# A change to a kernel

A Trainium2 kernel in raw Bass. Each change is traced through the code before it is run; then its result is given, and at the end why.

## The inputs

From the reference program:

~~~python
D_MODEL = 1024
BATCH = 1
SEQ = 512
DEPTH = 1
DEC_BATCH = 8
DEC_SEQ = 1
PAST_LEN = 2048
PAGE_SIZE = 128
MIX_WIDTH = D_MODEL
HEAD_DIM = 64
ATTN_WIDTH = MIX_WIDTH // 2
N_Q_HEADS = ATTN_WIDTH // HEAD_DIM
N_KV_HEADS = 2
GQA_GROUP = N_Q_HEADS // N_KV_HEADS
KV_WIDTH = N_KV_HEADS * HEAD_DIM
WINDOW = 128
GM_WIDTH = MIX_WIDTH - ATTN_WIDTH
GM_GROUPS = 4
GM_DIM = GM_WIDTH // GM_GROUPS
CHUNK = 128
D_FF = 2816
PLE_DIM = 256
IN_COLS = ATTN_WIDTH + 2 * KV_WIDTH + 2 * GM_WIDTH
SPLITS = (ATTN_WIDTH, ATTN_WIDTH + KV_WIDTH, ATTN_WIDTH + 2 * KV_WIDTH,
          ATTN_WIDTH + 2 * KV_WIDTH + GM_WIDTH)
RMS_EPS = 1e-6
LN_EPS = 1e-5
ATTN_SCALE = HEAD_DIM ** -0.5
kernel_name = "hymba_swa_sink_gmlp_macaron_step"
_drawn_inputs = setup_inputs
def setup_inputs(seed: int = 0) -> dict:
    key = jax.random.key(seed)
    ks = iter(jax.random.split(key, 40))
    f32 = jnp.float32
    L, D, F = DEPTH, D_MODEL, D_FF
    def nrm(shape, scale):
        return jax.random.normal(next(ks), shape, f32) * scale
    def gain(shape):
        return 1.0 + nrm(shape, 0.05)
    return {
        "x_prompt": nrm((BATCH, SEQ, D), 1.0),
        "x_sample": nrm((DEC_BATCH, DEC_SEQ, D), 1.0),
        "cache_k_win": nrm((L, DEC_BATCH, WINDOW, N_KV_HEADS, HEAD_DIM), 1.0),
        "cache_v_win": nrm((L, DEC_BATCH, WINDOW, N_KV_HEADS, HEAD_DIM), 1.0),
        "p_prompt": nrm((L, BATCH, SEQ, PLE_DIM), 1.0),
        "p_sample": nrm((L, DEC_BATCH, DEC_SEQ, PLE_DIM), 1.0),
        "g_ffn1": gain((L, D)),
        "w1_ffn1": nrm((L, D, F), D ** -0.5),
        "w3_ffn1": nrm((L, D, F), D ** -0.5),
        "w2_ffn1": nrm((L, F, D), F ** -0.5),
        "g_mix": gain((L, D)),
        "w_in": nrm((L, D, IN_COLS), D ** -0.5),
        "b_in": nrm((L, IN_COLS), 0.02),
        "attn_sinks": nrm((L, N_Q_HEADS), 0.5),
        "gm_ln_g": gain((L, GM_WIDTH)),
        "gm_ln_b": nrm((L, GM_WIDTH), 0.02),
        "gm_w_s": nrm((L, GM_GROUPS, CHUNK, CHUNK), CHUNK ** -0.5),
        "gm_b_s": 1.0 + nrm((L, GM_GROUPS, CHUNK), 0.1),
        "w_out": nrm((L, MIX_WIDTH, D), MIX_WIDTH ** -0.5),
        "b_out": nrm((L, D), 0.02),
        "g_ffn2": gain((L, D)),
        "w1_ffn2": nrm((L, D, F), D ** -0.5),
        "w3_ffn2": nrm((L, D, F), D ** -0.5),
        "w2_ffn2": nrm((L, F, D), F ** -0.5),
        "g_ple": gain((L, D)),
        "w_ple_gate": nrm((L, D, D), D ** -0.5),
        "w_ple_proj": nrm((L, PLE_DIM, D), PLE_DIM ** -0.5),
        "g_final": gain((D,)),
    }
def setup_inputs(seed=0):
    import zlib
    import numpy as np
    out = dict(_drawn_inputs(seed))
    spreads = {}
    factors = {'attn_sinks': 8.0, 'gm_ln_b': 2.855, 'b_out': 3.337, 'g_ffn2': 3.458, 'g_ple': 169.957}
    for name, (base, spread) in spreads.items():
        noise = np.random.default_rng([zlib.crc32(name.encode()), seed]).standard_normal(out[name].shape)
        drawn = base * np.exp(spread * noise) if base else spread * noise
        out[name] = __import__('jax').numpy.asarray(drawn.astype(out[name].dtype))
    for name, factor in factors.items():
        out[name] = (out[name] * factor).astype(out[name].dtype)
    return out
~~~

## The kernel

This version passes the check below. Parts that the changes do not touch are left out, as marked.

~~~python
import collections
from contextlib import ExitStack
import concourse.bass as bass
from concourse import mybir
F32 = mybir.dt.float32
F32R = mybir.dt.float32r
I32 = mybir.dt.int32
ALU = mybir.AluOpType
ACT = mybir.ActivationFunctionType
AX_X = mybir.AxisListType.X
P = 128
D, FF, PLE = 1024, 2816, 256
TP, TS = 512, 8
T = TP + TS
HALF = T // 2
NB = TP // P
KD, KF, KP = D // P, FF // P, PLE // P
HD, NQ, NKV, GQ = 64, 8, 2, 4
GM, GG = 512, 4
# ... lines 20 to 24 left out
GELU_K = 0.044715 ** 0.5
# ... lines 26 to 34 left out
C_BOUT, C_Q, C_K, C_V, C_U, C_G, C_FIN, C_LNG, C_LNB, N_COLS = 32, 40, 44, 45, 46, 50, 54, 62, 66, 70
Q = HALF
N_IN = 14
SLOT_CELL = (1, 3, 5, 8, 10, 12)
MIX_SLOTS = (3, 2, 0, 1)
# ... lines 40 to 46 stand in the diff
STD_PAIR = (0, 1, 2, 0, 1, 2, 0, 3)
# ... lines 48 to 51 left out
N_STD = 8
# ... lines 53 to 64 left out
def ffn_steps():
    loads = ffn_loads()
    steps = []
    def prep(i):
# ... lines 69 to 73 left out
        if kind == "up":
            return [("w", "up", n) for n in arg[0]]
        return [("w", "down", arg[0], m) for m in arg[1]]
# ... lines 77 to 89 stand in the diff
        ahead = prep(i + 1)
        if kind == "up":
            for n in arg[0]:
                steps.append(("up", n))
# ... lines 94 to 134 left out
        else:
# ... lines 136 to 152 left out
            else:
                for r, m in enumerate(ms):
# ... lines 155 to 160 stand in the diff
    if s == 0:
# ... lines 162 to 179 left out
        for key in (last_keys(0) + [("out", m) for m in range(KD)] if s == 0 else last_keys(1)):
# ... lines 181 to 183 left out
    cell, slot, free, raw, index = {}, {}, {}, {}, {}
    def tile(key, s_, parts=1):
# ... lines 186 to 191 left out
        index[key] = len(index)
# ... lines 193 to 269 left out
    steps = []
# ... lines 271 to 280 left out
def hybrid_decoder_layer(nc, a, o):
    steps = mixer_steps()
    ffn = ffn_steps()
    done, cell, slot, free, raw, index = weight_plan(ffn)
    with ExitStack() as ctx:
        def sb(name, shape, dt=F32, scope=ctx):
            return scope.enter_context(nc.sbuf_tensor(name, shape, dt))
        def skip(scope, nbytes, name):
            sb(name, [P, nbytes // 4], scope=scope)
        def sem(name):
            return ctx.enter_context(nc.semaphore(name))
        x = sb("x", [P, KD, T])
# ... lines 293 to 300 stand in the diff
        cols = sb("cols", [P, N_COLS])
        cols_g = sb("cols_g", [P, N_COLS])
        var = sb("var", [P, 8])
        rs = sb("rs", [P, 8])
        rs_i = sb("rs_i", [P, 8], I32)
        rs_t = sb("rs_t", [P, 8])
        W_CELL, XO = 512 * 4, 7 * 4 * Q * 4
        with ExitStack() as s:
            wh = sb("w_hi", [P, 14, 512], F32R, s)
            with ExitStack() as under:
# ... lines 311 to 316 stand in the diff
            xo_lo = sb("xo_lo", [P, 7, 4, Q], F32R, s)
            h_hi = sb("h_hi", [P, KD, T], F32R, s)
            h_lo = sb("h_lo", [P, KD, T], F32R, s)
            abuf = sb("ab", [P, 2, 4, Q], scope=s)
            bbuf = sb("bb", [P, 4, Q], scope=s)
            snap = sb("snap", [P, 3, Q], scope=s)
        W_END = 28 * W_CELL + 2 * 4096
        with ExitStack() as s:
            skip(s, W_END, "skip_rows")
            x_rows = sb("x_rows", [P, NB, D], scope=s)
            sq_rows = sb("sq_rows", [P, 2, D], scope=s)
            xs_rows = sb("xs_rows", [P, D], scope=s)
            rows = sb("rows", [N_COLS, P], scope=s)
# ... lines 330 to 378 left out
        with ExitStack() as s:
# ... lines 380 to 382 left out
            p_t = sb("p_t", [P, KP, T], scope=s)
            p_hi = sb("p_hi", [P, KP, T], F32R, s)
            p_lo = sb("p_lo", [P, KP, T], F32R, s)
# ... lines 386 to 388 left out
            y = sb("y", [P, NB + 1, D], scope=s)
        xg = {0: (h_hi, h_lo), 1: (xb_hi, xb_lo), 2: (h_hi, h_lo), 3: (xb_hi, xb_lo)}
        ps = ctx.enter_context(nc.psum_tensor("ps", [P, 8, 512], F32))
        raw_in = [sem(f"raw_in{i}") for i in range(10)]
# ... lines 393 to 398 stand in the diff
        cols_turned, cols_ready = sem("cols_turned"), sem("cols_ready")
        x_turned = sem("x_turned")
        x_ready = sem("x_ready")
        xg_hi_ready, xg_lo_ready = sem("xg_hi_ready"), sem("xg_lo_ready")
        p_turned, p_ready = sem("p_turned"), sem("p_ready")
# ... lines 404 to 413 left out
        gate_made, x_added = sem("gate_made"), sem("x_added")
# ... lines 415 to 421 stand in the diff
        z_scaled, z_done = sem("z_scaled"), sem("z_done")
# ... lines 423 to 445 left out
        pple_hi, pple_lo, pp_made, pp_ready = sem("pple_hi"), sem("pple_lo"), sem("pp_made"), sem("pp_ready")
        z_ready, gate_ready, gated = sem("z_ready"), sem("gate_ready"), sem("gated")
        first_half = sem("first_half")
# ... lines 449 to 455 stand in the diff
        out_done = sem("out_done")
        def pair(i, width=HALF):
# ... lines 458 to 460 left out
        def halves(ap):
            return ap.rearrange("p (h t) -> p h t", h=2)
        def col(c):
            return cols[:, c:c + 1]
        def w_at(t, key):
            c = cell[key]
            width = 2 * len(CHUNKS[key[2]]) * P if key[0] == "down" else KD * P
            return t[:, c:c + 2, :].rearrange("p a c -> p (a c)")[:, 0:width]
# ... lines 469 to 471 left out
        def xo_at(t, op):
# ... lines 473 to 478 stand in the diff
            if c == 3:
# ... lines 480 to 490 stand in the diff
            elif key in down_index:
# ... lines 492 to 497 stand in the diff
                i = summed.index(key)
                eng.wait_ge(lo_in[i % 2], 16 * (i // 2 + 1))
# ... lines 500 to 504 left out
        w_dram = {n: a[n][0].rearrange("(k p) c -> p k c", p=P)
# ... lines 506 to 513 left out
        def _(sp_):
# ... lines 515 to 517 left out
            def load(key, src):
                slot_free(key)
                kn = src.shape[1]
                dst = w_at(w_raw, key).rearrange("p (k c) -> p k c", k=kn)
                sp_.dma_start(dst, src).then_inc(raw_in[slot[key]], 16)
# ... lines 523 to 536 left out
            def load_ffn(s, first=0):
                for kind, *arg in ffn_loads():
                    if kind == "unit":
                        load_unit(s, arg[0])
                    elif kind == "up":
                        for n in arg[0]:
                            if n >= first:
                                load(("up", s, n), w_dram[up_names[s][n % 2]][:, :, n // 2 * P:n // 2 * P + P])
                    else:
                        c, ms = arg
# ... lines 547 to 555 stand in the diff
                c0 = offset[name[0]] + (int(name[1]) * P if name[0] in "ug" else 0)
                if name[0] == "q":
                    j = int(name[1])
                    slot_free(key)
                    for c in range(NKV):
                        src = w_dram["w_in"][:, :, c * 256 + j * HD:c * 256 + (j + 1) * HD]
                        dst = w_at(w_raw, key).rearrange("p (k c d) -> p k c d", k=KD, c=NKV)[:, :, c, :]
                        sp_.dma_start(dst, src).then_inc(raw_in[slot[key]], 16)
# ... lines 564 to 597 left out
        def _(act):
            def split_hi(key):
                act.wait_ge(raw_in[slot[key]], raw[key])
                nc.scalar.activation(w_at(wh, key), w_at(w_raw, key), ACT.Copy).then_inc(w_hi_ready, 1)
                if key in summed:
                    act.wait_ge(w_hi_ready, index[key] + 1)
                    nc.scalar.activation(w_at(wl, key), w_at(wh, key).bitcast(F32), ACT.Copy,
                                         scale=-1.0).then_inc(w_negated, 1)
# ... lines 606 to 615 left out
            def ffn_stage(s):
                for kind, *arg in ffn:
                    if kind == "w":
                        split_hi(std_key(s, arg))
                    elif kind == "swi_a":
# ... lines 621 to 626 left out
                        nc.scalar.activation(tb, ta, ACT.Tanh, scale=0.5).then_inc(tanh_ready, 1)
# ... lines 628 to 641 stand in the diff
                        act.wait_ge(raw_in[3 * half], raw[("a11", s, j)])
                        act.wait_ge(raw_in[6 + half], raw[("a12", s, j)])
                        nc.scalar.activation(w_cells(wh, s, j, "a11", 2), w_cells(w_raw, s, j, "a11", 2),
                                             ACT.Copy).then_inc(unit_hi, 1)
                    elif kind == "w_hi_13":
                        j, = arg
                        act.wait_ge(w_summed, 4 * (N_UNIT * s + j) + 2)
                        nc.scalar.activation(w_cells(wh, s, j, "s1", 2), w_cells(w_raw, s, j, "s1", 2),
                                             ACT.Copy).then_inc(unit_hi, 1)
# ... lines 651 to 686 left out
                    elif kind == "h_hi":
                        p, = arg
                        k = 2 * p % KD
                        if p < 2:
                            act.wait_ge(unit_done, done[("up", s, N_STD - 1)])
                            act.wait_ge(h_ready, 13 * s + 2 * p + 2)
                        else:
                            act.wait_ge(h_ready, 13 * s + 4 + p - 1)
                            if p >= 4:
                                c = (0, 0, 0, 1, 1, 1, 2)[p - 4]
                                act.wait_ge(unit_done, done[("down", s, c, KD - 1)])
                        nc.scalar.activation(flat(h_hi[:, k:k + 2, :]), flat(abuf[:, p % 2, :, :]),
# ... lines 699 to 743 stand in the diff
# ... lines 744 to 761 left out
            for kind, *arg in steps:
# ... lines 763 to 855 left out
                elif kind == "s_take":
                    act.wait_ge(s_out, 1)
                    for c in range(NKV):
                        part = slice(c * HD, (c + 1) * HD)
                        nc.scalar.activation(mix_hi[part, 0:4, TP:T],
                                             s_o[part, :, c * GQ:(c + 1) * GQ].rearrange("p s j -> p j s"),
                                             ACT.Copy).then_inc(s_hi, 1)
            for m in range(KD):
                split_hi(mix_keys[N_IN + m + 3])
# ... lines 865 to 872 stand in the diff
            for m in range(N_WHOLE):
                if m:
                    for key in last_keys(1)[5 + m:6 + m]:
                        split_hi(key)
                    act.wait_ge(gated, m)
                act.wait_ge(z_ready, m + 1)
                nc.scalar.activation(tb, ta, ACT.Tanh, scale=0.5).then_inc(gate_ready, 1)
# ... lines 880 to 901 left out
            for h in range(2):
                nc.scalar.activation(y[0:TS, NB, h * 512:(h + 1) * 512], ps[0:TS, Y_BANKS[NB][h], :],
                                     ACT.Copy, scale=rs[0:TS, NB:NB + 1]).then_inc(y_ready[NB], 1)
# ... lines 905 to 911 left out
# ... lines 912 to 918 stand in the diff
                    i = summed.index(key)
                    pool.wait_ge(w_negated, i + 1)
                    if i > 1:
                        pool.wait_ge(lo_in[i % 2], 16 * (i // 2))
                    pool.dma_start(w_at(wl, key).rearrange("p (k c) -> p k c", k=KD),
                                   w_dram[up_names[s][n % 2]][:, :, n // 2 * P:n // 2 * P + P],
                                   accum_op=ALU.add).then_inc(lo_in[i % 2], 16)
                    return
                pool.wait_ge(w_hi_ready, index[key] + 1)
                nc.gpsimd.tensor_tensor(w_at(wl, key), w_at(w_raw, key), w_at(wh, key).bitcast(F32),
                                        ALU.subtract).then_inc(w_lo_ready, 1)
# ... lines 930 to 937 left out
            def ffn_stage(s):
                for kind, *arg in ffn:
                    if kind == "w":
                        split_lo(std_key(s, arg))
                    elif kind == "w_lo_22":
# ... lines 943 to 945 left out
# ... lines 946 to 951 stand in the diff
                        pool.wait_ge(h_hi_ready, 11 * s + p + 1)
                        nc.gpsimd.tensor_tensor(flat(h_lo[:, k:k + 2, :]), flat(abuf[:, p % 2, :, :]),
                                                flat(h_hi[:, k:k + 2, :]).bitcast(F32),
                                                ALU.subtract).then_inc(h_lo_ready, 1)
# ... lines 956 to 959 left out
            nc.gpsimd.memset(ident[:], 0.0).then_inc(consts_ready, 1)
            nc.gpsimd.memset(ones[:], 1.0).then_inc(consts_ready, 1)
            nc.gpsimd.memset(var[:], 1.0).then_inc(consts_ready, 1)
# ... lines 963 to 970 stand in the diff
# ... lines 971 to 1012 left out
        def _(dve):
            chain = [0]
            def link(ins):
                chain[0] += 1
                ins.then_inc(dve_step, 1)
                dve.wait_ge(dve_step, chain[0])
            def rsqrt():
                link(nc.vector.tensor_scalar(rs_i[:], var[:].bitcast(I32), 1, None, ALU.logical_shift_right))
                link(nc.vector.tensor_scalar(rs[:].bitcast(I32), rs_i[:], -1.0, RSQRT_SEED, ALU.mult, ALU.add))
                for _ in range(3):
# ... lines 1023 to 1025 left out
                    link(nc.vector.scalar_tensor_tensor(out=rs[:], in0=rs_t[:], scalar=1.5, in1=rs[:], op0=ALU.add,
                                                        op1=ALU.mult))
            def stat_rsqrt(stat):
                if stat:
# ... lines 1030 to 1036 stand in the diff
                                             ALU.mult, ALU.add))
                rsqrt()
            def stat_diag(stat):
                stat_rsqrt(stat)
                nc.vector.tensor_tensor(diag[:, 0:TP].rearrange("p (b t) -> p b t", t=P),
                                        ident[:].unsqueeze(1).broadcast_to([P, NB, P]),
                                        rs[:, 0:NB].unsqueeze(2).broadcast_to([P, NB, P]),
                                        ALU.mult).then_inc(diag_ready, 1)
                nc.vector.tensor_scalar(diag[0:TS, TP:T], ident[0:TS, 0:TS], rs[0:TS, NB:NB + 1], None,
                                        ALU.mult).then_inc(diag_ready, 1)
            def x_lo(stat, m):
                dve.wait_ge(xg_hi_ready, 8 * stat + m + 1)
                nc.vector.scalar_tensor_tensor(out=xg[stat][1][:, m, :], in0=x[:, m, :], scalar=col(8 * stat + m),
                                               in1=xg[stat][0][:, m, :].bitcast(F32),
                                               op0=ALU.mult, op1=ALU.subtract).then_inc(xg_lo_ready, 1)
            def take_turned(dst, p):
                nc.vector.tensor_copy(dst[:, 0:TP], ps[:, 2 * p, :])
                return nc.vector.tensor_copy(dst[:, TP:T], ps[:, 2 * p + 1, 0:TS])
            def ffn_stage(s):
                if s:
                    dve.wait_ge(out_done, 16 * 8)
                for kind, *arg in ffn:
# ... lines 1059 to 1087 left out
                    elif kind == "xn":
                        m, = arg
# ... lines 1090 to 1124 stand in the diff
                        j, = arg
# ... lines 1126 to 1157 left out
                    elif kind == "comb":
# ... lines 1159 to 1163 left out
                        if q == 11:
# ... lines 1165 to 1168 left out
                            ins = nc.vector.tensor_tensor(dst[:, 0, :], ps[:, b + 1, 0:Q], snap[:, 0, :], ALU.add)
                        elif q == 12:
                            dve.wait_ge(unit_done, done[("prod", s, j, 3)])
                            dve.wait_ge(snapped, 3 * g + 3)
                            ins = nc.vector.tensor_tensor(dst[:, 1, :], ps[:, b + 2, 0:Q], snap[:, 2, :], ALU.add)
                        else:
                            dve.wait_ge(unit_done, done[("prod", s, j, 7)])
                            dve.wait_ge(snapped, 3 * g + 2)
                            ins = nc.vector.tensor_tensor(dst[:, 3, :], ps[:, b, 0:Q], snap[:, 1, :], ALU.add)
# ... lines 1178 to 1201 left out
                    elif kind == "x_add":
# ... lines 1203 to 1209 left out
                        if c == 3:
                            x_lo(2 * s + 1, m)
                    elif kind == "p_turn" and s:
# ... lines 1213 to 1236 stand in the diff
            n_gelu = 0
            for kind, *arg in steps:
                if [kind, *arg] in (["gemm", 12, 7], ["gemm", 13, 6], ["out", 0, 6]):
                    key = first_out[arg[0] - 12 if kind == "gemm" else 2]
                    dve.wait_ge(w_hi_ready, index[key] + 1)
                    nc.vector.tensor_tensor(w_at(wl, key), w_at(w_raw, key), w_at(wh, key).bitcast(F32),
                                            ALU.subtract).then_inc(out_lo, 1)
# ... lines 1244 to 1412 left out
                elif kind == "s_lo":
                    for c in range(NKV):
                        part = slice(c * HD, (c + 1) * HD)
                        dve.wait_ge(s_hi, c + 1)
                        nc.vector.tensor_tensor(mix_lo[part, 0:4, TP:T],
                                                s_o[part, :, c * GQ:(c + 1) * GQ].rearrange("p s j -> p j s"),
                                                mix_hi[part, 0:4, TP:T].bitcast(F32), ALU.subtract).then_inc(s_lo, 1)
            for m in range(KD):
                dve.wait_ge(unit_done, done[("out", m)])
                nc.vector.scalar_tensor_tensor(out=halves(x[:, m, :]), in0=pair((m + 1) % 3), scalar=col(C_BOUT + m),
                                               in1=halves(x[:, m, :]), op0=ALU.add,
                                               op1=ALU.add).then_inc(x_ready, 1)
# ... lines 1425 to 1432 stand in the diff
                else:
                    dve.wait_ge(pp_made, 3 * (m // 4) + m % 4 + 1)
                nc.vector.tensor_copy(halves(pp[:, m, :]), pair(1 + m % 2)).then_inc(pp_ready, 1)
# ... lines 1436 to 1519 left out
        def _(pe):
# ... lines 1521 to 1546 left out
            def stat_out(stat):
                pe.wait_ge(diag_ready, 2 * (stat + 1))
                pe.matmul(ps[:, 6, :], ones[:], diag[:, 0:TP], start=True, stop=True)
                pe.matmul(ps[:, 7, 8:8 + TS], ones[0:TS, :], diag[0:TS, TP:T], start=True,
                          stop=True).then_inc(stat_spread, 1)
            def turn(dst, src, n=P):
                return pe.transpose(dst, src, ident[0:n, 0:n])
            def turn_tile(rows_, s_rows, c, p):
                for b in range(NB):
                    turn(ps[:, 2 * p, b * P:(b + 1) * P], rows_[:, b, c * P:(c + 1) * P])
                return turn(ps[:, 2 * p + 1, 0:TS], s_rows[0:TS, c * P:(c + 1) * P], TS)
            def product(s, j, r):
# ... lines 1559 to 1562 left out
                    pe.wait_ge(unit_lo22, g + 1)
# ... lines 1564 to 1570 stand in the diff
                    elif j == 1:
# ... lines 1572 to 1636 left out
            def ffn_stage(s, vectors=None):
                src = xg[2 * s]
                for kind, *arg in ffn:
                    if kind == "up":
                        n, = arg
                        ready, between = None, []
                        if n < 3:
                            if s:
                                pe.wait_ge(x_ready, 8 + 6 + n)
                            if n == 0:
                                ready = (xg_lo_ready, 16 * s)
# ... lines 1648 to 1654 stand in the diff
                            pe.wait_ge(ab_ready, 4 * s + 1)
# ... lines 1656 to 1670 left out
                    elif kind == "p_turn" and s:
# ... lines 1672 to 1675 left out
                            pe.wait_ge(x_ready, 16 + 4)
# ... lines 1677 to 1694 stand in the diff
# ... lines 1695 to 1952 left out
def kernel(**inputs):
# ... lines 1954 to 1958 left out
    arrays, ins, outs = {}, {}, {}
    for name in _INS:
        arr = _np.ascontiguousarray(inputs[name])
        arrays[f"in_{name}_dram"] = arr
        ins[name] = nc.dram_tensor(f"in_{name}_dram", arr.shape, _mybir.dt.from_np(arr.dtype),
# ... lines 1964 to 1969 left out
~~~

## The check

Each version is built for the chip and then run in the instruction-level simulator with its race detector on. The run must end, and the outputs must be finite and agree with the reference within bounds. A version can fail by a data race, a semaphore race, a deadlock, NaN or inf, wrong values, a read of memory that it has not written, or a refusal by the build. The simulator fills memory that was never written with NaN and refuses most reads of bytes that still belong to an earlier tile. The race detector takes semaphore waits and drains, with what follows from them, as order. Queue order serves between TensorE's matmuls and transposes, except in the row-tile case below; on another engine it does not order a compute instruction's write after an earlier compute instruction's read, whatever the distance. It also counts as data races, when nothing orders them, two engines on one PSUM bank and 32-partition quadrant, reads included; two matmuls from different row tiles of one tiling mode into one bank and quadrant; and two Pool instructions in which different Q7 cores both read or both write the same 16 partitions, the cores being counted from each operand's start partition. A wait on an engine's compute instruction covers its earlier compute instructions. Most reads of SBUF or PSUM bytes last written under another tensor's name are refused, padding included.

## Change 1, to the kernel above

~~~diff
--- before.py
+++ after.py
@@ -40,7 +40,11 @@
 LAST_SLOTS = (5, 0, 1, 2, 3, 4)
 CELL = {"a22": 0, "a11": 1, "a12": 2, "s1": 3, "s3": 4, "s2": 5, "s4": 6}
 B11, B21, B22, U1, T3, U2, T4 = range(7)
-XO_ORDER = (B11, U1, U2, B21, B22, T3, T4)
+X_BY_DVE = (0, 2, 3, 5)
+X_BY_ACT = (1, 4, 6, 7)
+XO_HI = (B21, B22, B11, U1, U2, T3, T4)
+XO_ADDED = (B21, B22, B11)
+XO_LO = (U1, U2, T3, T4)
 PRODUCT = {1: ("a11", B11, 0, True), 5: ("s1", U1, 2, True), 4: ("a22", T4, 0, False), 6: ("s2", U2, 0, False),
            2: ("a12", B21, 1, True), 3: ("s4", B22, 2, False), 7: ("s3", T3, 0, False)}
 UNIT_SIDE = (1, 0, 1, 0, 0, 1, 0, 1, 0, 1, 1, 0, 1, 0, 0, 1, 0, 1)
@@ -77,13 +81,15 @@
     side = {
         0: [("w", "up", 3), ("w", "up", 4)],
         1: [("w", "up", 5), ("swi_a", 0), ("xn", 0), ("xn", 1), ("xn", 2), ("xn", 3)],
-        2: [("w", "up", 6), ("swi_b", 0), ("xn", 4), ("xn", 5), ("xn", 6), ("xn", 7), ("xsum", 0), ("xsum", 1)],
-        3: [("w", "up", 7), ("swi_a", 1), ("xsum", 2), ("xsum", 3), ("xo_hi", 0), ("xo_hi", 1), ("xo_hi", 2)],
-        4: [("swi_b", 1), ("xo_lo", 0), ("xo_lo", 1), ("xo_hi", 3), ("xo_hi", 4)],
-        5: [("swi_a", 2), ("xo_hi", 5), ("xo_hi", 6), ("xo_lo", 2), ("xo_lo", 3), ("xo_lo", 4), ("xo_lo", 5)],
+        2: [("w", "up", 6), ("swi_b", 0), ("xn", 4), ("xn", 5), ("xn", 6), ("xn", 7), ("xo_hi", B21), ("xo_neg", B21),
+            ("xo_hi", B22), ("xo_neg", B22), ("xo_hi", B11), ("xo_neg", B11), ("xsum", 0), ("xsum", 1)],
+        3: [("w", "up", 7), ("swi_a", 1), ("xsum", 2), ("xsum", 3), ("xo_hi", U1), ("xo_hi", U2),
+            ("xo_add", B21), ("xo_add", B22), ("xo_add", B11)],
+        4: [("swi_b", 1), ("xo_lo", U1), ("xo_lo", U2)],
+        5: [("swi_a", 2), ("xo_hi", T3), ("xo_lo", T3)],
         6: [("w_sum13", 0), ("w_hi_a", 0), ("swi_b", 2), ("w_sum24", 0), ("w_hi_13", 0), ("w_lo_a", 0),
             ("w_hi_24", 0)],
-        7: [("w_lo_13", 0), ("w_hi_22", 0), ("swi_a", 3), ("w_lo_24", 0), ("w_lo_22", 0), ("xo_lo", 6)],
+        7: [("w_lo_13", 0), ("w_hi_22", 0), ("swi_a", 3), ("w_lo_24", 0), ("w_lo_22", 0), ("xo_hi", T4), ("xo_lo", T4)],
     }
     last = None
     for i, (kind, *arg) in enumerate(loads):
@@ -155,6 +161,8 @@
                     steps += [("down", c, m)] + q[r] + [("x_add", c, m)]
                     if c == 3 and m in (4, 5):
                         steps.append(("p_turn", m - 4))
+                    elif c == 3 and m == 6:
+                        steps.append(("p_split",))
             last = "down"
     return steps
 def last_keys(s):
@@ -293,8 +301,9 @@
         tt = sb("tt", [P, 3, T])
         ta, tb, tq = tt[:, 0, :], tt[:, 1, :], tt[:, 2, :]
         rstd = sb("rstd", [P, T])
-        sq = sb("sq", [P, T])
-        ssq = sb("ssq", [P, T])
+        sqs = sb("sqs", [P, 2, T])
+        sq, ssq = sqs[:, 0, :], sqs[:, 1, :]
+        b12 = sqs[:].rearrange("p a (h t) -> p (a h) t", t=Q)
         diag = sb("diag", [P, T])
         ident = sb("ident", [P, P])
         ones = sb("ones", [P, P])
@@ -311,6 +320,9 @@
                 w_raw = sb("w_raw", [P, 14, 512], scope=under)
             wl = sb("w_lo", [P, 14, 512], F32R, s)
             w_a2 = sb("w_a2", [P, 2, 1024], scope=s)
+            with ExitStack() as under:
+                skip(under, 5 * 4 * Q * 4, "skip_b2x")
+                b2x = sb("b2x", [P, 2, 4, Q], scope=under)
             xo_hi = sb("xo_hi", [P, 7, 4, Q], F32R, s)
             with ExitStack() as under:
                 xo_raw = sb("xo_raw", [P, 7, 4, Q], scope=under)
@@ -393,6 +405,8 @@
         w_hi_ready, w_lo_ready = sem("w_hi_ready"), sem("w_lo_ready")
         unit_done = sem("unit_done")
         x_in = [sem(f"x_in{i}") for i in range(NB + 1)]
+        x_in_right = [sem(f"x_in_right{i}") for i in range(NB)]
+        samples_turned, up_lo = sem("samples_turned"), sem("up_lo")
         p_in, ps_in = sem("p_in"), sem("ps_in")
         gain_in, rows_in = sem("gain_in"), sem("rows_in")
         consts_ready = sem("consts_ready")
@@ -415,7 +429,8 @@
         w_negated, down_lo, out_lo = sem("w_negated"), sem("down_lo"), sem("out_lo")
         lo_in = [sem(f"lo_in{i}") for i in range(2)]
         xn_made, xo_summed = sem("xn_made"), sem("xo_summed")
-        xo_hi_ready, xo_lo_ready = sem("xo_hi_ready"), sem("xo_lo_ready")
+        xo_hi_ready, xo_lo_ready, xo_negated = sem("xo_hi_ready"), sem("xo_lo_ready"), sem("xo_negated")
+        xo_added = [sem(f"xo_added{i}") for i in range(len(XO_ADDED))]
         mix_in = sem("mix_in")
         cache_in, ws_in = sem("cache_in"), sem("ws_in")
         mask_ready = sem("mask_ready")
@@ -449,7 +464,7 @@
         gate_lo = sem("gate_lo")
         row_sums, rs_ready = sem("row_sums"), sem("rs_ready")
         sums_taken = sem("sums_taken")
-        x_odd, x_even = sem("x_odd"), sem("x_even")
+        x_by_act, x_by_dve = sem("x_by_act"), sem("x_by_dve")
         xf_ready = sem("xf_ready")
         y_turned = sem("y_turned")
         y_ready = [sem(f"y_ready{b}") for b in range(NB + 1)]
@@ -473,6 +488,12 @@
             return t[:, op, :, :].rearrange("p k t -> p (k t)")
         def flat(ap):
             return ap.rearrange("p a t -> p (a t)")
+        def xo_source(op):
+            if op == B11:
+                return flat(bbuf[:])
+            if op in (B21, B22):
+                return flat(b2x[:, op - B21, :, :])
+            return xo_at(xo_raw, op)
         def banks(first, step):
             return ps[:, first:first + step + 1:step, 0:HALF]
         def down_banks(c, m):
@@ -480,11 +501,13 @@
                 return LAST_DOWN_BANKS[m]
             return ((6, 1), (3 - 3 * UNIT_SIDE[(3, 9, 13)[c]], 1))[m % 2]
         down_index = {key: i for i, key in enumerate(key for key in index if key[0] == "down")}
-        summed = [("up", 0, n) for n in range(2, N_STD)] + [("up", 1, n) for n in range(3, N_STD)]
+        summed = [("up", 0, n) for n in range(4, N_STD)] + [("up", 1, n) for n in range(3, N_STD)]
         first_out = [("out", m) for m in range(3)]
         late_gates = [("gate", m) for m in range(4, KD)]
+        first_up = [("up", 0, n) for n in range(4)]
         by_pool = {key: i for i, key in enumerate(key for key in index if key[0] != "down" and key not in summed
-                                                  and key not in first_out and key not in late_gates)}
+                                                  and key not in first_out and key not in late_gates
+                                                  and key not in first_up)}
         def lo_wait(eng, key):
             if key in by_pool:
                 eng.wait_ge(w_lo_ready, by_pool[key] + 1)
@@ -492,6 +515,8 @@
                 eng.wait_ge(down_lo, down_index[key] + 1)
             elif key in first_out:
                 eng.wait_ge(out_lo, first_out.index(key) + 1)
+            elif key in first_up:
+                eng.wait_ge(up_lo, first_up.index(key) + 1)
             elif key in late_gates:
                 eng.wait_ge(gate_lo, late_gates.index(key) + 1)
             else:
@@ -547,9 +572,26 @@
                         k0, k1 = 2 * CHUNKS[c][0], 2 * CHUNKS[c][-1] + 2
                         for m in ms:
                             load(("down", s, c, m), w_dram[down_names[s]][:, k0:k1, m * P:(m + 1) * P])
-            for b in range(NB):
-                sp_.dma_start(x_rows[:, b, :], a["x_prompt"][0, b * P:(b + 1) * P, :]).then_inc(x_in[b], 16)
-            load_ffn(0)
+            for h, landed in enumerate((x_in, x_in_right)):
+                for b in range(NB):
+                    part = slice(h * 512, (h + 1) * 512)
+                    sp_.dma_start(x_rows[:, b, part], a["x_prompt"][0, b * P:(b + 1) * P, part]).then_inc(landed[b], 16)
+                if h == 0:
+                    load(("up", 0, 0), w_dram["w1_ffn1"][:, :, 0:P])
+            load(("up", 0, 1), w_dram["w3_ffn1"][:, :, 0:P])
+            r0 = KD
+            for name in ("g_mix", "g_ffn2", "g_ple", "b_out"):
+                sp_.dma_start(rows[r0:r0 + 8, :], a[name][0].rearrange("(k p) -> k p", p=P)).then_inc(rows_in, 16)
+                r0 += 8
+            b_in = a["b_in"][0]
+            for c in range(NKV):
+                sp_.dma_start(rows[C_Q:C_Q + GQ, c * HD:(c + 1) * HD],
+                              b_in[c * GQ * HD:(c + 1) * GQ * HD].rearrange("(j d) -> j d", d=HD)).then_inc(rows_in, 16)
+            sp_.dma_start(rows[C_K:C_FIN, :], b_in[512:1792].rearrange("(k p) -> k p", p=P)).then_inc(rows_in, 16)
+            sp_.dma_start(rows[C_FIN:C_LNG, :], a["g_final"].rearrange("(k p) -> k p", p=P)).then_inc(rows_in, 16)
+            for r0, name in ((C_LNG, "gm_ln_g"), (C_LNB, "gm_ln_b")):
+                sp_.dma_start(rows[r0:r0 + GG, :], a[name][0].rearrange("(k p) -> k p", p=P)).then_inc(rows_in, 16)
+            load_ffn(0, 2)
             offset = {"q": 0, "k": 512, "v": 640, "u": 768, "g": 1280}
             for u, name in enumerate(IN_ORDER):
                 key = ("in", u)
@@ -628,14 +670,20 @@
                     elif kind == "up" and arg[0] == 1:
                         spread(2 * s)
                     elif kind == "xo_hi":
-                        i, = arg
-                        op = XO_ORDER[i]
-                        if op in (B11, B21, B22):
+                        op, = arg
+                        if op in XO_ADDED:
                             act.wait_ge(xn_made, 8 * s + 8)
+                        elif op in (T3, T4):
+                            act.wait_ge(xo_summed, 4 * s + 4)
+                            act.wait_ge(xo_added[(T3, T4).index(op)], 16 * (s + 1))
                         else:
                             act.wait_ge(xo_summed, 4 * s + 1 + (U1, T3, U2, T4).index(op))
-                        nc.scalar.activation(xo_at(xo_hi, op), xo_at(xo_raw, op),
-                                             ACT.Copy).then_inc(xo_hi_ready, 1)
+                        nc.scalar.activation(xo_at(xo_hi, op), xo_source(op), ACT.Copy).then_inc(xo_hi_ready, 1)
+                    elif kind == "xo_neg":
+                        op, = arg
+                        act.wait_ge(xo_hi_ready, 7 * s + XO_HI.index(op) + 1)
+                        nc.scalar.activation(xo_at(xo_lo, op), xo_at(xo_hi, op).bitcast(F32), ACT.Copy,
+                                             scale=-1.0).then_inc(xo_negated, 1)
                     elif kind == "w_hi_a":
                         j, = arg
                         half = slot[("unit", s, j)]
@@ -699,45 +747,45 @@
                                              ACT.Copy).then_inc(h_hi_ready, 1)
                     elif kind == "x_add" and arg[0] == 3:
                         x_hi(2 * s + 1, arg[1])
+                    elif kind == "p_split" and s:
+                        act.wait_ge(p_ready, KP)
+                        nc.scalar.activation(p_hi[:], p_t[:], ACT.Copy).then_inc(pple_hi, 1)
             act.dma_start(rows[0:KD, :], a["g_ffn1"][0].rearrange("(k p) -> k p", p=P)).then_inc(gain_in, 16)
             act.dma_start(xs_rows[0:TS, :], a["x_sample"].rearrange("b t d -> (b t) d")).then_inc(x_in[NB], 16)
-            r0 = KD
-            for name in ("g_mix", "g_ffn2", "g_ple", "b_out"):
-                act.dma_start(rows[r0:r0 + 8, :], a[name][0].rearrange("(k p) -> k p", p=P)).then_inc(rows_in, 16)
-                r0 += 8
-            b_in = a["b_in"][0]
-            for c in range(NKV):
-                act.dma_start(rows[C_Q:C_Q + GQ, c * HD:(c + 1) * HD],
-                              b_in[c * GQ * HD:(c + 1) * GQ * HD].rearrange("(j d) -> j d", d=HD)).then_inc(rows_in, 16)
-            act.dma_start(rows[C_K:C_FIN, :], b_in[512:1792].rearrange("(k p) -> k p", p=P)).then_inc(rows_in, 16)
-            act.dma_start(rows[C_FIN:C_LNG, :], a["g_final"].rearrange("(k p) -> k p", p=P)).then_inc(rows_in, 16)
-            for r0, name in ((C_LNG, "gm_ln_g"), (C_LNB, "gm_ln_b")):
-                act.dma_start(rows[r0:r0 + GG, :], a[name][0].rearrange("(k p) -> k p", p=P)).then_inc(rows_in, 16)
             act.wait_ge(consts_ready, 2)
             nc.scalar.activation(tt[:, 1, 0:P], ones[:], ACT.Copy)
             act.wait_ge(x_in[NB], 16)
             nc.scalar.activation(sq_rows[0:TS, 1, :], xs_rows[0:TS, :], ACT.Square,
                                  accum_out=rs_t[0:TS, NB:NB + 1]).then_inc(row_sums, 1)
+            act.wait_ge(x_in[3], 16)
+            act.wait_ge(row_sums, 1)
+            nc.scalar.activation(sq_rows[:, 1, 0:512], x_rows[:, 3, 0:512], ACT.Square,
+                                 accum_out=rs[:, 3:4]).then_inc(row_sums, 1)
+            act.wait_ge(cols_ready, 1)
+            act.wait_ge(x_by_dve, 1)
+            def x_copy(m):
+                act.wait_ge(x_turned, m + 1)
+                nc.scalar.activation(x[:, m, 0:TP], ps[:, 2 + m % 4, :], ACT.Copy).then_inc(x_by_act, 1)
+            def first_hi(m):
+                if m in X_BY_ACT:
+                    act.wait_ge(x_by_act, X_BY_ACT.index(m) + 1)
+                else:
+                    act.wait_ge(x_by_dve, X_BY_DVE.index(m) + 2)
+                nc.scalar.activation(h_hi[:, m, :], x[:, m, :], ACT.Copy, scale=col(m)).then_inc(xg_hi_ready, 1)
+            x_copy(1)
+            first_hi(0)
+            split_hi(("up", 0, 0))
+            for m in range(1, KD):
+                if m > 1 and m in X_BY_ACT:
+                    x_copy(m)
+                first_hi(m)
+            split_hi(("up", 0, 1))
+            split_hi(("up", 0, 2))
             for b in range(2):
-                act.wait_ge(x_in[b], 16)
-                act.wait_ge(row_sums, b + 1)
-                nc.scalar.activation(sq_rows[:, 1, :], x_rows[:, b, :], ACT.Square,
+                act.wait_ge(x_in_right[b], 16)
+                act.wait_ge(row_sums, b + 2)
+                nc.scalar.activation(sq_rows[:, 1, 512:D], x_rows[:, b, 512:D], ACT.Square,
                                      accum_out=rs_t[:, b:b + 1]).then_inc(row_sums, 1)
-            act.wait_ge(cols_ready, 1)
-            for m in range(KD):
-                if m % 2:
-                    act.wait_ge(x_turned, m + 1)
-                    nc.scalar.activation(x[:, m, 0:TP], ps[:, 2 * (1 + m % 3), :], ACT.Copy)
-                    nc.scalar.activation(x[:, m, TP:T], ps[:, 2 * (1 + m % 3) + 1, 0:TS], ACT.Copy).then_inc(x_odd, 1)
-                    act.wait_ge(x_odd, m // 2 + 1)
-                else:
-                    act.wait_ge(x_even, m // 2 + 1)
-                nc.scalar.activation(h_hi[:, m, :], x[:, m, :], ACT.Copy, scale=col(m)).then_inc(xg_hi_ready, 1)
-                if m == 1:
-                    split_hi(("up", 0, 0))
-                elif m == 5:
-                    split_hi(("up", 0, 1))
-            split_hi(("up", 0, 2))
             ffn_stage(0)
             act.wait_ge(unit_done, done[("down", 0, 3, KD - 1)])
             act.dma_start(cache_k[:], a["cache_k_win"][0].rearrange("b w h d -> w b (h d)")).then_inc(cache_in, 16)
@@ -865,8 +913,6 @@
                 x_hi(2, m)
             act.wait_ge(out_done, 16 * 8)
             ffn_stage(1)
-            act.wait_ge(p_ready, KP)
-            nc.scalar.activation(p_hi[:], p_t[:], ACT.Copy).then_inc(pple_hi, 1)
             for key in last_keys(1)[3:6]:
                 split_hi(key)
             spread(3)
@@ -912,7 +958,7 @@
         @block.gpsimd
         def _(pool):
             def split_lo(key):
-                if key[0] == "down" or key in first_out:
+                if key[0] == "down" or key in first_out or key in first_up:
                     return
                 if key in summed:
                     _, s, n = key
@@ -946,6 +992,11 @@
                         nc.gpsimd.tensor_tensor(w_cells(wl, s, j, "a22"), w_a2[:, g % 2, 512:1024],
                                                 w_cells(wh, s, j, "a22").bitcast(F32),
                                                 ALU.subtract).then_inc(unit_lo22, 1)
+                    elif kind == "xo_add":
+                        op, = arg
+                        i = XO_ADDED.index(op)
+                        pool.wait_ge(xo_negated, 3 * s + i + 1)
+                        pool.dma_start(xo_at(xo_lo, op), xo_source(op), accum_op=ALU.add).then_inc(xo_added[i], 16)
                     elif kind == "h_lo" and 0 < arg[0] < 10:
                         p, = arg
                         k = 2 * p % KD
@@ -963,8 +1014,6 @@
             pool.wait_ge(consts_ready, 3)
             nc.gpsimd.affine_select(out=ident[:], in_=ident[:], compare_op=ALU.not_equal, fill=1.0, base=0,
                                     pattern=[[-1, P]], channel_multiplier=1).then_inc(consts_ready, 1)
-            for n in range(3):
-                split_lo(("up", 0, n))
             ffn_stage(0)
             clear_ssq(2)
             pool.wait_ge(unit_done, done[("down", 0, 3, KD - 1)])
@@ -1030,7 +1079,7 @@
                     dve.wait_ge(stat_summed, stat)
                     sums = ps[:, STAT_BANK[stat], 0:NB + 1]
                 else:
-                    dve.wait_ge(row_sums, 3)
+                    dve.wait_ge(row_sums, 4)
                     sums = rs_t[:, 0:NB + 1]
                 link(nc.vector.tensor_scalar(var[:, 0:NB], sums[:, 0:NB], 1.0 / D, RMS_EPS, ALU.mult, ALU.add))
                 link(nc.vector.tensor_scalar(var[0:TS, NB:NB + 1], sums[0:TS, NB:NB + 1], 1.0 / D, RMS_EPS,
@@ -1090,35 +1139,34 @@
                         g_col = col(16 * s + m)
                         if m < 4:
                             nc.vector.scalar_tensor_tensor(
-                                out=xo_raw[:, B11, m, :], in0=x[:, m, 0:HALF], scalar=g_col,
+                                out=bbuf[:, m, :], in0=x[:, m, 0:HALF], scalar=g_col,
                                 in1=rstd[:, 0:HALF], op0=ALU.mult, op1=ALU.mult)
                             nc.vector.scalar_tensor_tensor(
-                                out=bbuf[:, m, :], in0=x[:, m, HALF:T], scalar=g_col,
+                                out=b12[:, m, :], in0=x[:, m, HALF:T], scalar=g_col,
                                 in1=rstd[:, HALF:T], op0=ALU.mult, op1=ALU.mult).then_inc(xn_made, 1)
                         else:
                             nc.vector.scalar_tensor_tensor(
-                                out=xo_raw[:, B21:B22 + 1, m - 4, :], in0=halves(x[:, m, :]),
+                                out=b2x[:, :, m - 4, :], in0=halves(x[:, m, :]),
                                 scalar=g_col, in1=halves(rstd[:]), op0=ALU.mult, op1=ALU.mult).then_inc(xn_made, 1)
                     elif kind == "xsum":
                         i, = arg
                         if i == 0:
                             dve.wait_ge(xn_made, 8 * s + 8)
-                            ins = nc.vector.tensor_tensor(xo_at(xo_raw, U1), xo_at(xo_raw, B11), flat(bbuf[:]), ALU.subtract)
+                            ins = nc.vector.tensor_tensor(xo_at(xo_raw, U1), xo_source(B11), flat(b12), ALU.subtract)
                         elif i == 1:
-                            ins = nc.vector.tensor_tensor(xo_at(xo_raw, T3), xo_at(xo_raw, B22), flat(bbuf[:]), ALU.subtract)
+                            ins = nc.vector.tensor_tensor(xo_at(xo_raw, T3), xo_source(B22), flat(b12), ALU.subtract)
                         elif i == 2:
                             dve.wait_ge(xo_summed, 4 * s + 2)
                             ins = nc.vector.scalar_tensor_tensor(out=xo_at(xo_raw, U2), in0=xo_at(xo_raw, T3), scalar=-1.0,
-                                                                 in1=xo_at(xo_raw, B11), op0=ALU.mult, op1=ALU.subtract)
+                                                                 in1=xo_source(B11), op0=ALU.mult, op1=ALU.subtract)
                         else:
                             dve.wait_ge(xo_summed, 4 * s + 3)
                             ins = nc.vector.scalar_tensor_tensor(out=xo_at(xo_raw, T4), in0=xo_at(xo_raw, U2), scalar=-1.0,
-                                                                 in1=xo_at(xo_raw, B21), op0=ALU.mult, op1=ALU.subtract)
+                                                                 in1=xo_source(B21), op0=ALU.mult, op1=ALU.subtract)
                         ins.then_inc(xo_summed, 1)
                     elif kind == "xo_lo":
-                        i, = arg
-                        op = XO_ORDER[i]
-                        dve.wait_ge(xo_hi_ready, 7 * s + i + 1)
+                        op, = arg
+                        dve.wait_ge(xo_hi_ready, 7 * s + XO_HI.index(op) + 1)
                         nc.vector.tensor_tensor(xo_at(xo_lo, op), xo_at(xo_raw, op), xo_at(xo_hi, op).bitcast(F32),
                                                 ALU.subtract).then_inc(xo_lo_ready, 1)
                     elif kind == "w_sum13":
@@ -1213,24 +1261,53 @@
                         k, = arg
                         dve.wait_ge(p_turned, k + 1)
                         take_turned(p_t[:, k, :], 3 - k).then_inc(p_ready, 1)
+                    elif kind == "p_split" and s:
+                        dve.wait_ge(pple_hi, 1)
+                        nc.vector.tensor_tensor(p_lo[:], p_t[:], p_hi[:].bitcast(F32), ALU.subtract).then_inc(pple_lo, 1)
+            def x_copy(m):
+                dve.wait_ge(x_turned, m + 1)
+                nc.vector.tensor_copy(x[:, m, 0:TP], ps[:, 2 + m % 4, :]).then_inc(x_by_dve, 1)
+            def first_lo(n):
+                key = first_up[n]
+                dve.wait_ge(w_hi_ready, index[key] + 1)
+                nc.vector.tensor_tensor(w_at(wl, key), w_at(w_raw, key), w_at(wh, key).bitcast(F32),
+                                        ALU.subtract).then_inc(up_lo, 1)
+            def row_square(b, part, sums):
+                link(nc.vector.tensor_tensor_reduce(out=sq_rows[:, 0, part], in0=x_rows[:, b, part],
+                                                    in1=x_rows[:, b, part], scale=1.0, scalar=0.0, op0=ALU.mult,
+                                                    op1=ALU.add, accum_out=sums[:, b:b + 1]))
             dve.wait_ge(cols_turned, 1)
-            nc.vector.tensor_copy(cols[:, 0:KD], ps[:, 6, 0:KD]).then_inc(cols_ready, 1)
+            nc.vector.tensor_copy(cols[:, 0:KD], ps[:, 7, 0:KD]).then_inc(cols_ready, 1)
+            dve.wait_ge(cols_ready, 1)
+            dve.wait_ge(samples_turned, 1)
+            nc.vector.tensor_copy(x[:, :, TP:T], ps[:, 6, 0:KD * TS].rearrange("p (k s) -> p k s", s=TS)
+                                  ).then_inc(x_by_dve, 1)
+            for b in range(3):
+                dve.wait_ge(x_in[b], 16)
+                row_square(b, slice(0, 512), rs)
+            dve.wait_ge(x_by_dve, 1)
+            for m in X_BY_DVE[0:3]:
+                x_copy(m)
+            dve.wait_ge(x_by_dve, 4)
+            x_lo(0, 0)
+            first_lo(0)
+            for m in range(1, 4):
+                x_lo(0, m)
+            x_copy(5)
+            dve.wait_ge(x_by_dve, 5)
+            for m in range(4, KD):
+                x_lo(0, m)
+            first_lo(1)
             for b in range(2, NB):
-                dve.wait_ge(x_in[b], 16)
-                link(nc.vector.tensor_tensor_reduce(out=sq_rows[:, 0, :], in0=x_rows[:, b, :], in1=x_rows[:, b, :],
-                                                    scale=1.0, scalar=0.0, op0=ALU.mult, op1=ALU.add,
-                                                    accum_out=rs_t[:, b:b + 1]))
-            dve.wait_ge(cols_ready, 1)
-            for m in range(0, KD, 2):
-                dve.wait_ge(x_turned, m + 1)
-                take_turned(x[:, m, :], 1 + m % 3).then_inc(x_even, 1)
-                if m:
-                    x_lo(0, m - 1)
-                x_lo(0, m)
-            x_lo(0, KD - 1)
-            stat_diag(0)
+                dve.wait_ge(x_in_right[b], 16)
+                row_square(b, slice(512, D), rs_t)
+            dve.wait_ge(row_sums, 4)
+            link(nc.vector.tensor_tensor(rs_t[:, 0:NB], rs_t[:, 0:NB], rs[:, 0:NB], ALU.add))
+            first_lo(2)
             dve.wait_ge(cols_turned, 2)
             nc.vector.tensor_copy(cols[:, KD:N_COLS], ps[:, 7, KD:N_COLS]).then_inc(cols_ready, 1)
+            stat_diag(0)
+            first_lo(3)
             dve.wait_ge(cols_ready, 2)
             link(nc.vector.tensor_scalar(cols_g[:, KD:N_COLS], cols[:, KD:N_COLS], GELU_K, None, ALU.mult))
             ffn_stage(0)
@@ -1425,8 +1502,6 @@
                 x_lo(2, m)
             stat_diag(2)
             ffn_stage(1)
-            dve.wait_ge(pple_hi, 1)
-            nc.vector.tensor_tensor(p_lo[:], p_t[:], p_hi[:].bitcast(F32), ALU.subtract).then_inc(pple_lo, 1)
             for m in range(KD):
                 if m % 4 == 3:
                     dve.wait_ge(unit_done, done[("proj", m // 4)])
@@ -1564,7 +1639,10 @@
                 else:
                     pe.wait_ge(unit_lo, 3 * g + {"a11": 1, "a12": 1, "s1": 2, "s3": 2, "s2": 3, "s4": 3}[name])
                 if j == 0 or r == 4:
-                    pe.wait_ge(xo_lo_ready, 7 * s + XO_ORDER.index(op) + 1)
+                    if op in XO_ADDED:
+                        pe.wait_ge(xo_added[XO_ADDED.index(op)], 16 * (s + 1))
+                    else:
+                        pe.wait_ge(xo_lo_ready, 4 * s + XO_LO.index(op) + 1)
                 if r == 1:
                     if j == 0:
                         pe.wait_ge(ab_ready, 4 * s + 3)
@@ -1648,7 +1726,9 @@
                                 if s:
                                     between = [(6, lambda: stat_sum(2))]
                             elif n == 1:
-                                between = [(6, lambda: stat_out(2))] if s else [(1, vectors), (5, first_stat_out)]
+                                between = [(6, lambda: stat_out(2))] if s else [(1, vectors)]
+                            elif not s:
+                                between = [(3, first_stat_out)]
                         elif n == 3:
                             pe.wait_ge(a_ready, 4 * s + 1)
                         elif n == 4:
@@ -1677,18 +1757,26 @@
                         turn_tile(p_rows, ps_rows, k, 3 - k).then_inc(p_turned, 1)
             pe.wait_ge(consts_ready, 4)
             pe.wait_ge(gain_in, 16)
-            pe.transpose(ps[:, 6, 0:KD], rows[0:KD, :], ident[0:KD, 0:KD]).then_inc(cols_turned, 1)
-            for s_ in x_in:
-                pe.wait_ge(s_, 16)
+            pe.transpose(ps[:, 7, 0:KD], rows[0:KD, :], ident[0:KD, 0:KD]).then_inc(cols_turned, 1)
+            pe.wait_ge(x_in[NB], 16)
             for m in range(KD):
-                if m >= 3:
-                    pe.wait_ge((x_odd, x_even)[m % 2], (m - 3) // 2 + 1)
-                elif m == 2:
-                    pe.wait_ge(cols_ready, 1)
-                turn_tile(x_rows, xs_rows, m, 1 + m % 3).then_inc(x_turned, 1)
+                ins = turn(ps[:, 6, m * TS:(m + 1) * TS], xs_rows[0:TS, m * P:(m + 1) * P], TS)
+            ins.then_inc(samples_turned, 1)
+            for h, landed in enumerate((x_in, x_in_right)):
+                for b in range(NB):
+                    pe.wait_ge(landed[b], 16)
+                    for m in range(4 * h, 4 * h + 4):
+                        if h and b == 0:
+                            if m - 4 in X_BY_ACT:
+                                pe.wait_ge(x_by_act, X_BY_ACT.index(m - 4) + 1)
+                            else:
+                                pe.wait_ge(x_by_dve, X_BY_DVE.index(m - 4) + 2)
+                        ins = turn(ps[:, 2 + m % 4, b * P:(b + 1) * P], x_rows[:, b, m * P:(m + 1) * P])
+                        if b == NB - 1:
+                            ins.then_inc(x_turned, 1)
             def turn_vectors():
                 pe.wait_ge(rows_in, 16 * 10)
-                pe.wait_ge(x_odd, 3)
+                pe.wait_ge(cols_ready, 1)
                 pe.transpose(ps[:, 7, 0:N_COLS], rows[0:N_COLS, :], ident[0:N_COLS, 0:N_COLS]).then_inc(cols_turned, 1)
             ffn_stage(0, turn_vectors)
             for kind, *arg in steps:
~~~

### Trace

1. Hunks in the diff's order.
 - Constants: `XO_ORDER` goes; `XO_HI`, `XO_ADDED`, `XO_LO`, `X_BY_DVE` and `X_BY_ACT` come. `B11, B21, B22, U1, T3, U2, T4 = range(7)` is untouched.
 - `side`: new order of `xo_hi`, with `xo_neg`, `xo_add` and `xo_lo`; `p_split` added.
 - SBUF: `sqs` holds `sq`, `ssq` and the view `b12`; `b2x` is laid under `xo_hi` behind a skip.
 - Semaphores: `x_in_right`, `samples_turned`, `up_lo`, `xo_negated`, `xo_added`, `x_by_act`, `x_by_dve`.
 - Helpers: `xo_source`, `summed`, `first_up`, `by_pool`, `lo_wait`.
 - SP: x in halves, vectors moved from ACT to SP.
 - ACT: `xo_hi`, `xo_neg`, `p_split` and a new opening.
 - Pool: `xo_add`, fewer `split_lo`.
 - DVE: `row_sums` to 4; `xn`, `xsum`, `xo_lo` and the opening.
 - PE: `product` waits, `first_stat_out` moved to n = 2, x turned in two halves over banks 2 to 5, samples in bank 6, gains in bank 7.

2. Opening, PSUM. `x_turned` rises once per m at b = 3, so m = 0..3 give 1..4. Tile m = 4 overwrites bank 2 only after `x_by_dve` >= 2, which is the samples copy plus m = 0. m = 5 waits `x_by_act` >= 1, m = 6 waits `x_by_dve` >= 3, and m = 7 waits >= 4. These match `X_BY_DVE = (0, 2, 3, 5)` with its offset of one. Each bank's reader has finished before PE writes it again.

3. Could the opening deadlock? DVE makes the gains copy first, then the samples copy, then three squares, then copies 0, 2 and 3. ACT's `x_copy(1)` needs `x_turned` 2 and `x_by_dve` 1. DVE's `x_copy(5)` needs `x_turned` 6, which needs copies 0 to 3, all issued before it; ACT's copy 1 precedes `first_hi(0)`. `x_lo(0, 3)` needs four `xg_hi_ready`, and `first_hi(3)` needs `x_by_dve` 4, already posted. No cycle appears.

4. Row sums. ACT increments are samples (1), right-hand block 3's left half (2), and b = 0, 1 right halves (3, 4). DVE waits `row_sums` 4 before adding `rs` to `rs_t`. Left sums of blocks 0..2 go to `rs[:, 0..2]` and block 3's to `rs[:, 3]`; right sums of blocks 2 and 3 come from DVE. Every column is filled, and `link` orders DVE's own columns.

5. Bank 7 holds the gains, and `turn_vectors` waits `cols_ready` 1 before rewriting it. DVE copies the vectors before `stat_diag(0)`, and `stat_out(0)` waits `diag_ready`, so bank 7 is free by then. Bank 6's samples were copied before as well.

6. `b2x` against the input rows. One operand is 4 * 260 * 4 = 4160 bytes. `b2x` covers bytes 20800 to 29120 from the start of `xo_hi`, which is `W_END`. `sq_rows` ends at 24576, `xs_rows` at 28672 and `rows` at 29184, so all three overlap it. Their last readers are behind `samples_turned`, `row_sums` 4 and `cols_turned` 2, all waited by DVE before `ffn_stage(0)`. The first write there is safe.

7. Which operands of `xo_hi` lie over `b2x`? `skip(under, 5 * 4 * Q * 4, "skip_b2x")` skips five operands, so `b2x[:, 0]` is over index 5 and `b2x[:, 1]` over index 6. By the `range(7)` line index 4 is T3, 5 is U2 and 6 is T4. So B21's source shares bytes with `xo_hi[U2]`, and B22's source with `xo_hi[T4]`.

8. Does the write of `xo_hi[U2]` wait for B21's readers? The guard `act.wait_ge(xo_added[(T3, T4).index(op)], 16 * (s + 1))` is given to T3 and T4 only. U2 takes the last branch: `xo_summed` >= 4s + 1 + 2, which at s = 0 is 3.
 - Reader one: `xsum` 3 computes T4 with `in1=xo_source(B21)`, that is `b2x[:, 0]`. It waits `xo_summed` >= 3 and posts the 4. Both ACT's U2 write and this DVE read are released by the same value 3. Nothing orders them.
 - Reader two: `pool.dma_start(xo_at(xo_lo, op), xo_source(op), accum_op=ALU.add)` for B21 waits only `xo_negated` 1 and posts `xo_added[0]`. ACT does not wait for that before U2; its first wait on `xo_added[0]` is at T3, in side 5, after U2 in side 3.
 The remaining waits between them on ACT are `swi_a` and the `xo_hi` of U1 (`xo_summed` 1). Those lie earlier, and cannot follow `xsum` 3, which itself waits for increment 3.

9. Could an unseen line close this? Reader one is closed only if ACT waits after `xsum` 3 ends. The printed U2 branch runs from its wait straight to the activation, and `xo_summed` 4 is not asked. Engines run independently without a semaphore, as the Trainium skill's architecture overview states. The race holds for s = 0 and s = 1.

10. Other uses. B22's bytes are T4's; T4 waits `xo_summed` 4 and `xo_added[1]`, so all B22 readers are covered. `xo_lo` of B21, B22 and B11 lies over unused `xo_raw` slots. The accumulate DMA follows `xo_negated`; PE waits `xo_added` 16(s+1), one DMA per semaphore per stage. Its op fits Pool: accumulation is SWDGE only, by the skill's DMA page.

11. `b12` over `sq` and `ssq`: whether a Pool `clear_ssq` for stat 1 can fall before `xsum` 1 is in left-out lines. That is not counted.

12. Weights: `first_up` are up 0..3, done by DVE with `up_lo` 1..4 in order, and `lo_wait` uses the same list. `p_split` runs after `p_turn` 0 and 1 and waits `p_ready`; DVE waits `pple_hi`. No fault there.

13. Weighing. The opening counts out. The ACT write of `xo_hi[U2]` against DVE's read of `b2x[:, 0]` in `xsum` 3, and against the Pool DMA reading it, is unordered on every schedule. If the write landed first, the read would instead meet bytes of another tensor's name, or U2's values; that depends on timing, while the race does not. The forecast is a data race in the first FFN stage.

Verdict before the run: it fails with a data race (chance of passing: 4 in 100).

### Result

The version failed with a data race.

~~~text
RaceCondition: Single-core race (core 0)
WRITE(xo_hi) without proper synchronization with prior op READ(b2x) which is DVE instruction #67, but this WRITE is only synchronized with DVE instructions through #66.
Prior Instruction I-2700 : DVE TensorScalarPtr wait:S[xo_summed]>=3 out=[dt.float32@xo_raw_set+6240:[[7280, 128], [1, 1040]]] in=[dt.float32@xo_raw_set+5200:[[7280, 128], [1, 1040]], -1, dt.float32@b2x_set:[[2080, 128], [1, 1040]]] op0=AluOpType.mult reverse0=False op1=AluOpType.subtract reverse1=False apply_transpose=False is_tensor_scalar_addr=False is_scalar_tensor_tensor=True is_tensor_tensor_scan=False negate_second_output=False  update:S[xo_summed]++1
Current Instruction I-660 : ACT Activation wait:S[xo_summed]>=3 out=[dt.float32r@xo_hi_set+5200:[[7280, 128], [1, 1040]]] in=[dt.float32@xo_raw_set+5200:[[7280, 128], [1, 1040]], 0, 1, 0] func=ActivationFunctionType.Copy  update:S[xo_hi_ready]++1
~~~

## Trying a fix

Step 8 found this: the message's DVE read of `b2x` is `xsum` 3, its ACT write at `xo_hi_set+5200` is index 5, U2, and both wait `xo_summed` >= 3. The guard must name U2 instead of T3; moving operands would leave the `xo_lo` U2 overwrite without that wait.

~~~diff
--- before.py
+++ after.py
@@ -674,7 +674,7 @@
                         if op in XO_ADDED:
                             act.wait_ge(xn_made, 8 * s + 8)
-                        elif op in (T3, T4):
+                        elif op in (U2, T4):
                             act.wait_ge(xo_summed, 4 * s + 4)
-                            act.wait_ge(xo_added[(T3, T4).index(op)], 16 * (s + 1))
+                            act.wait_ge(xo_added[(U2, T4).index(op)], 16 * (s + 1))
                         else:
                             act.wait_ge(xo_summed, 4 * s + 1 + (U1, T3, U2, T4).index(op))
~~~

U2 now waits for `xsum` 3 and B21's accumulate, T4 keeps B22's guard, and T3, at index 4 clear of `b2x`, needs only `xo_summed` 4s + 2. No cycle appears: `xo_add` B21 needs `xo_negated`, posted in side 2, and `xsum` 3 does not need U2's split. The wait also orders `xo_lo` U2 after `xsum` 3's read of `xo_raw`. The remaining risk is a hidden fault, such as `clear_ssq` against `b12` in left-out lines. Chance of passing: 80 in 100.

The patched version passed the check.

The run confirms the guard on U2; the patched version was not run on a chip. It cures the fault: both readers of `b2x[:, 0]` that step 8 names now precede the write. Given up is the overlap of U2's split with `xsum` 3 and B21's accumulate. The "must" of the try is too strong: the enum order U1, U2, T3, T4 would put T3 at index 5 under the printed guard and U2 clear of `b2x`, which also removes this pair. Whether `xo_lo` U2, now in side 4, would then be ordered after `xsum` 3 rests on left-out lines. `clear_ssq` was a guess at left-out lines.

## Why change 1 failed

The deciding rule, from the message and the Trainium skill's architecture overview, is that engines run in parallel and only a semaphore orders them; two instructions on different engines released by one count are not ordered by that count. Before the change B21's source stood in `xo_raw`, whose bytes `xo_hi` does not share, so U2's wait had only to cover U2's own source. A chip is exposed too: if ACT overwrites B21 first, T4 or B21's low part is computed from U2's values (not run).

The trace in hindsight. Step 8, resting on step 7's layout, decided it and names the very pair reported.

Step 8's remark that ACT's `swi_a` waits "cannot follow `xsum` 3" rests on left-out lines; the message settles it, since the write is ordered only through DVE #66. Its list of ACT's remaining waits also leaves out the split of `("w", "up", 7)` in side 3, which waits `raw_in` and `w_hi_ready`; the same message shows that these do not order the pair either. Step 11 left `clear_ssq` open on left-out lines; the patched version keeps `b12` over `sq` and `ssq` and passes, so the checker finds no race there.

The second pair of step 8, the Pool DMA reading B21 against the U2 write, is not in the message. It follows from the printed waits, and the patched version orders it: U2 now waits `xo_added[0]`.

To carry over. When a new buffer is overlaid on slots of an indexed array, compute from the enum which operand falls on each reused slot, and check that this operand's writer is ordered after every reader of the overlay's bytes in that slot, DMA included.
